# A change to a kernel

A Trainium2 kernel in raw Bass. Each change is traced through the code before it is run; then its result is given, and at the end why.

## The inputs

From the reference program:

~~~python
D_MODEL = 1024
BATCH = 1
SEQ = 512
DEPTH = 2
CTX_LEN = 256
GRID_W = 64
Q_BLOCK = 128
RET_CHUNK = 128
ROPE_BASE = 10000.0
NORM_EPS = 1e-6
N_MOD = 6
RET_HEADS = 4
RET_DK = 128
RET_DV = 256
RET_DECAY_START = 5.0
RET_BWD_OFFSET = 0.5
MLA_HEADS = 8
MLA_Q_RANK = 256
MLA_KV_RANK = 256
MLA_NOPE = 64
MLA_ROPE = 32
MLA_V = 128
GQA_HEADS = 8
GQA_KV_HEADS = 2
GQA_HD = 128
FFN_HIDDEN = ((8 * D_MODEL + 3 * 256 - 1) // (3 * 256)) * 256
RET_W = RET_HEADS * RET_DV
MLA_W = MLA_HEADS * MLA_V
GQA_W = GQA_HEADS * GQA_HD
N_BRANCH = 3
IN_SIZES = (
    RET_HEADS * RET_DK,
    RET_HEADS * RET_DK,
    RET_W,
    RET_W,
    MLA_Q_RANK,
    MLA_KV_RANK,
    MLA_ROPE,
    GQA_W,
    GQA_KV_HEADS * GQA_HD,
    GQA_KV_HEADS * GQA_HD,
    N_BRANCH * D_MODEL,
)
IN_DIM = sum(IN_SIZES)
kernel_name = 'hybrid_ret_mla_gqa_dit_trunk'
_drawn_inputs = setup_inputs
def setup_inputs(seed: int = 0) -> dict:
    key = jax.random.key(seed)
    ks = jax.random.split(key, 22)
    f32 = jnp.float32
    D = D_MODEL
    def normal(k, shape, s=1.0):
        return jax.random.normal(k, shape, f32) * s
    def dense(k, shape, fan_in, gain=1.0):
        return jax.random.normal(k, shape, f32) * (gain * fan_in ** -0.5)
    def norm_gain(k, shape):
        return 1.0 + 0.02 * jax.random.normal(k, shape, f32)
    return {
        'x': normal(ks[0], (BATCH, SEQ, D)),
        'c': normal(ks[1], (BATCH, D)),
        'ctx': normal(ks[2], (BATCH, CTX_LEN, D)),
        'c_ctx': normal(ks[3], (D,)),
        'w_mod': dense(ks[4], (DEPTH, D, N_MOD * D), D, 0.5),
        'b_mod': normal(ks[5], (DEPTH, N_MOD * D), 0.02),
        'g_mix': norm_gain(ks[6], (DEPTH, D)),
        'w_in': dense(ks[7], (DEPTH, D, IN_DIM), D),
        'g_mla_q': norm_gain(ks[8], (DEPTH, MLA_Q_RANK)),
        'g_mla_kv': norm_gain(ks[9], (DEPTH, MLA_KV_RANK)),
        'w_mla_qb': dense(ks[10], (DEPTH, MLA_Q_RANK, MLA_HEADS * (MLA_NOPE + MLA_ROPE)), MLA_Q_RANK),
        'w_mla_kvb': dense(ks[11], (DEPTH, MLA_KV_RANK, MLA_HEADS * (MLA_NOPE + MLA_V)), MLA_KV_RANK),
        'g_gqa_q': norm_gain(ks[12], (DEPTH, GQA_HD)),
        'g_gqa_k': norm_gain(ks[13], (DEPTH, GQA_HD)),
        'w_ret_o': dense(ks[14], (DEPTH, RET_W, D), RET_W),
        'w_mla_o': dense(ks[15], (DEPTH, MLA_W, D), MLA_W),
        'w_gqa_o': dense(ks[16], (DEPTH, GQA_W, D), GQA_W),
        'w_out': dense(ks[17], (DEPTH, D, D), D),
        'g_ffn': norm_gain(ks[18], (DEPTH, D)),
        'w_ffn_in': dense(ks[19], (DEPTH, D, 2 * FFN_HIDDEN), D),
        'w_ffn_out': dense(ks[20], (DEPTH, FFN_HIDDEN, D), FFN_HIDDEN),
        'g_final': norm_gain(ks[21], (D,)),
    }
def setup_inputs(seed=0):
    import zlib
    import numpy as np
    out = dict(_drawn_inputs(seed))
    spreads = {}
    factors = {'g_mix': 8.0,
     'g_mla_q': 8.0,
     'g_mla_kv': 8.0,
     'w_mla_qb': 2.944,
     'g_gqa_q': 8.0,
     'g_gqa_k': 8.0,
     'g_ffn': 6.684,
     'g_final': 2.743}
    for name, (base, spread) in spreads.items():
        noise = np.random.default_rng([zlib.crc32(name.encode()), seed]).standard_normal(out[name].shape)
        drawn = base * np.exp(spread * noise) if base else spread * noise
        out[name] = jnp.asarray(drawn.astype(out[name].dtype))
    for name, factor in factors.items():
        out[name] = (out[name] * factor).astype(out[name].dtype)
    return out
~~~

## The kernel

This version passes the check below. Parts that the changes do not touch are left out, as marked.

~~~python
from contextlib import ExitStack
import numpy as np
import concourse.bass as bass
from concourse import mybir
F32 = mybir.dt.float32
F32R = mybir.dt.float32r
ALU = mybir.AluOpType
ACT = mybir.ActivationFunctionType
AX = mybir.AxisListType
P = 128
D = 1024
LAT = 512
CTX = 256
TOK = LAT + CTX
DEPTH = 2
KT = D // P
# ... lines 17 to 26 left out
GROUPS = [(0, 8), (8, 8), (16, 6)]
N_MOD = 6
# ... lines 29 to 31 left out
CH = KT * P
# ... lines 33 to 50 left out
DEC2 = LAT + P
DEC = DEC1 + DEC2
def add(a, b, times=1):
    out = dict(a)
    for name, n in b.items():
        out[name] = out.get(name, 0) + n * times
    return out
PLAIN = {"e_hi": 1}
VECTOR = {"m_in": 1, "m_prod": 1, "m_row": 1, "m_fold": 1, "m_add": 1}
GATED = {"chunk": 1, "free0": 1, "g_out": 1}
VALUES = {"vt": 1, "vt_hi": 1, "vt_lo": 1}
ROPED = {"v_c": 1, "v_s": 2, "v_full": 1, "v_hi": 1, "v_lo": 1}
NORMED = {"v_stat": 1, "v_std": 1, "v_rstd": 1, "v_norm": 1}
LAG = {"s_rinv": 1, "s_pn": 1, "t_ready": 2, "t_hi": 2, "t_lo": 2, "y_ready": 2, "y_hi": 2, "y_lo": 2}
def attention(nq, first=0, last=0):
    out = {name: nq for name in ("s_ready", "s_max", "s_nm", "s_exp")}
    for name, lag in LAG.items():
        out[name] = (nq // 2 if name[0] == "y" else nq) + lag * (last - first)
    return out
def total(*parts):
    out = {}
    for part in parts:
        out = add(out, part)
    return out
def plan():
    phases, now = [], {"f_lo": 2, "y_lo": 1, "m_add": 1}
    def phase(kind, layer, turns, per, once=(), **args):
        nonlocal now
        once = dict(once)
        phases.append(dict(kind=kind, layer=layer, turns=turns, per=per, base=dict(now), once=once, **args))
        now = add(add(now, once), per, turns)
    for layer in range(DEPTH):
# ... lines 83 to 88 left out
        if layer == 0:
            phase("squares", layer, 0, {}, squares, nt=TOK)
            phase("mod", layer, 0, {}, {"m_prod": 4, "m_row": 4, "m_fold": 1, "m_add": 1})
        phase("mods", layer, 0, {}, {"mod": 1 + layer}, gains=range(1 + layer))
        summed = {"sq_used": 1, "n_std": 1, "n_rstd": 1, "n_diag": 1, "n_bc": 1}
        if layer:
            phase("summed", layer, 0, {}, summed, nt=TOK)
        phase("norm", layer, 0, {}, norm, nt=TOK, first=True)
        phase("mla_in", layer, 0, {}, total(
            {"chunk": 6, "free0": 3, "free1": 2, "v_stat": 2, "v_std": 2, "v_rstd": 2,
             "v_norm": 4, "v_hi": 5, "v_lo": 5, "tab": 1}, ROPED))
        head = total({"chunk": 2, "free0": 3, "k_ready": 1}, PLAIN, PLAIN, ROPED)
        att = attention(nq)
        phase("mla_first", layer, 0, {}, total(head, head, GATED, attention(nq, first=1)), nt=nt)
        phase("mla", layer, MLA_HEADS // 2 - 1, total(head, GATED, head, GATED, att, att), nt=nt)
        phase("mla_last", layer, 0, {}, total(GATED, attention(nq, last=1)), nt=nt)
        nmod = 1 - layer
        merge = total({"chunk": 2, "free0": 1, "free1": 1, "mg_add": 2, "g_in": 2, "g_sig": 2}, *[VECTOR] * (2 * nmod))
        phase("merge", layer, KT // 2, add(merge, {"mg_add": -2}), nt=nt, first=True, nmod=nmod, j0=2 * KT,
              g0=NGATE * layer)
        phase("gqa_in", layer, 0, {}, total(
            {"tab": 1}, *[total({"chunk": 2, "free0": 1, "free1": 1}, VALUES, ROPED, NORMED)] * GQA_KV))
        query = total({"chunk": 1, "free0": 1}, NORMED, ROPED)
        phase("gqa_first", layer, 0, {}, total(query, query, GATED, GATED, attention(nq, first=1)), nt=nt)
        phase("gqa", layer, GQA_HEADS // 2 - 1, total(query, query, *[GATED] * 4, att, att), nt=nt)
        phase("gqa_last", layer, 0, {}, total(GATED, GATED, attention(nq, last=1)), nt=nt)
        phase("merge", layer, KT // 2, merge, nt=nt, first=False, nmod=nmod, j0=3 * KT, g0=NGATE * layer + KT)
        phase("ret", layer, RET_HEADS, total(
            {"chunk": 6, "free0": 4, "free1": 4, "dec": 1, "rs_ready": units, "rs_sd": units,
             "rs_hi": units, "rs_lo": units, "rs_used": units, "v_stat": 1, "v_std": 1, "v_rstd": 1,
             "y_sq": 2, "v_full": 2, "v_hi": 2, "v_lo": 2}, ROPED, ROPED, VALUES), nt=nt)
        phase("merge", layer, KT // 2, merge, nt=nt, first=False, nmod=nmod, j0=4 * KT, g0=NGATE * layer + 2 * KT)
        phase("z", layer, 0, {}, {"z_hi": KT, "z_lo": KT}, nt=nt)
        phase("zero", layer, 0, {}, {"o_acc": 2})
        sums = {"o_sq": 2, "o_acc": 2}
        phase("out", layer, KT // 2, total({"chunk": 2, "free0": 1, "free1": 1}, sums, *[VECTOR] * (2 * nmod)),
              nt=nt, kt=KT, mod=2, nmod=nmod, j0=5 * KT, home=0, sums=True)
        if layer == 0:
            phase("mods", layer, 0, {}, {"mod": 1}, gains=(1,))
        phase("summed", layer, 0, {}, summed, nt=nt)
        phase("norm", layer, 0, {}, norm, nt=nt, first=False)
        for g, (t0, n) in enumerate(GROUPS):
            phase("ffn", layer, n // 2, {"chunk": 4, "free0": 2, "free1": 2, "f_hi": 2, "f_lo": 2},
                  nt=nt, paired=g == 0)
            nmod = 2 - 2 * layer
            last = g == len(GROUPS) - 1
            if last:
                phase("zero", layer, 0, {}, {"o_acc": 2})
            phase("out", layer, KT // 2, total({"chunk": 2, "free0": 1, "free1": 1}, sums if last else {},
                                               *[VECTOR] * (2 * nmod)),
                  nt=nt, kt=n, mod=5, nmod=nmod, j0=2 * KT * g, home=1, sums=last)
    phase("summed", DEPTH - 1, 0, {}, summed, nt=LAT)
    phase("final", DEPTH - 1, 0, {}, {}, nt=LAT)
    return phases, now
PHASES, TOTALS = plan()
NCHUNK = TOTALS["chunk"]
class At:
    def __init__(self, ph, i=0, end=False):
        self.base, self.per, self.i = ph["base"], ph["per"], i
        if end:
            self.base, self.i = add(add(ph["base"], ph["once"]), ph["per"], ph["turns"]), 0
    def v(self, name, k=0):
        per = self.per.get(name, 0)
        at = self.base.get(name, 0) + k
        return at + self.i * per if per else at
    def slot(self, k):
        return (self.base.get("chunk", 0) + k) % 2
    def half(self, k):
        return (self.base.get("chunk", 0) + k) // 2 + 1 + self.i * (self.per.get("chunk", 0) // 2)
class Tiles:
    def __init__(self, at, ka, nq, first):
        self.at, self.ka, self.nq, self.first = at, ka, nq, first
    def v(self, name, m):
        n = self.nq // 2 if name[0] == "y" else self.nq
        return self.at.v(name, self.ka * n + m + 1 + (0 if self.first else LAG.get(name, 0)))
    def steps(self, last):
        return self.nq + (3 if last else 0)
    def has(self, m):
        return m < self.nq and (m >= 0 or not self.first)
    def prob(self, m):
# ... lines 169 to 179 left out
def build(nc, a):
    ctx = ExitStack()
    with ctx:
# ... lines 183 to 185 left out
        def sem(name):
            if name not in sems:
                sems[name] = ctx.enter_context(nc.semaphore(name))
            return sems[name]
        at = (nc.sbuf_base + 31) // 32 * 32
# ... lines 191 to 193 left out
        at = (nc.sbuf_base + 31) // 32 * 32
        early = nc.alloc_sbuf_tensor_at("early", [P, EARLY, CH], F32, offset=at)
        hh, hl = sb("hh", [P, KT, TOK], F32R), sb("hl", [P, KT, TOK], F32R)
        at = (nc.sbuf_base + 31) // 32 * 32
        yh, yl = sb("yh", [P, KT, TOK], F32R), sb("yl", [P, KT, TOK], F32R)
        side = nc.alloc_sbuf_tensor_at("side", [P, KT, TOK], F32, offset=at)
        raw = sb("raw", [P, 2, CH])
        wh, wl = sb("wh", [P, 2, CH], F32R), sb("wl", [P, 2, CH], F32R)
# ... lines 202 to 206 left out
        prob = sb("prob", [P, 4, TOK])
        pth, ptl = sb("pth", [P, 6, 2 * P], F32R), sb("ptl", [P, 6, 2 * P], F32R)
        rope = sb("rope", [P, 2, LAT])
        at = (nc.sbuf_base + 31) // 32 * 32
        fence = sb("fence", [P, DEC + 8])
        dec = nc.alloc_sbuf_tensor_at("dec", [P, DEC], F32, offset=at)
# ... lines 213 to 220 stand in the diff
        bmod = sb("bmod", [P, DEPTH, N_MOD * KT])
        cvec, csil = sb("cvec", [P, KT, 2]), sb("csil", [P, KT, STRIP])
        sel = sb("sel", [P, 2])
        mods = sb("mods", [P, DEPTH, N_MOD * KT, 2])
# ... lines 225 to 231 left out
        BANK = LAT
        def home(kind, i, k=0):
# ... lines 234 to 246 left out
        ROW = 5 * BANK
# ... lines 248 to 258 left out
        def _(sp):
# ... lines 260 to 263 left out
            for j in range(EARLY):
                sp.dma_start(early[:, j, :], a["wmod"][j]).then_inc(sem(f"early{j // 4}"), 16)
# ... lines 266 to 272 left out
        def _(act):
            def split(at, k):
                s = at.slot(k)
                act.wait_ge(sem(f"raw_in{s}"), at.half(k) * 16)
                used = at.v("chunk", k - 1)
                if not isinstance(used, int) or used > 0:
                    act.wait_ge(sem("product"), used)
                act.activation(wh[:, s, :], raw[:, s, :], ACT.Copy).then_inc(sem("w_hi"), 1)
            def plain(at, kc, slot, dst, rows=P, nt=TOK):
                act.wait_ge(sem("product"), at.v("chunk", kc + 1))
# ... lines 283 to 287 left out
            def roped(at, kc, kv, kf, slot, dst, rows, r0, nt, scale=1.0, before=lambda: None):
                act.wait_ge(sem("product"), at.v("chunk", kc + 1))
# ... lines 290 to 327 left out
            def gate_out(at, kc, f, kg, nt):
                act.wait_ge(sem("product"), at.v("chunk", kc + 1))
# ... lines 330 to 332 left out
                if nt > LAT:
                    stage, row = prob[:, 3, 0:nt], gate_row(out)
                    act.activation(stage, pair(0)[:, 0:nt], ACT.Copy).then_inc(sem("free0"), 1)
                else:
                    stage = side[:, 0:2, LAT:TOK]
                    row = gate_row(out)[:, 0:LAT].rearrange("p (a n) -> p a n", a=2)
                    act.activation(stage, pair(0)[:, 0:nt].rearrange("p (a n) -> p a n", a=2), ACT.Copy).then_inc(
                        sem("free0"), 1)
                act.wait_ge(sem("free0"), at.v("free0", f + 1))
                act.dma_start(row, stage).then_inc(sem("g_out"), 16)
            def mla_head(at, c0, f0, kp, kg, par, nt, gated=True, query=True):
                q, gs, k, v = mla_steps(nt // P)
                iq, ig, ik = mla_order(gated and query)
                def fill(n):
# ... lines 347 to 350 left out
                    if query and n == q:
                        act.wait_ge(sem("product"), at.v("chunk", c0 + iq + 1))
                        act.wait_ge(sem("v_lo"), at.v("v_lo", kp))
                        act.activation(tmp[:, 0, 0:nt], pair(0)[:, 0:nt], ACT.Copy).then_inc(sem("free0"), 1)
# ... lines 355 to 368 left out
            def gqa_query(at, c0, f0, kq, kg, par, nt, layer, gated=True, query=True):
# ... lines 370 to 372 left out
                def fill(n):
# ... lines 374 to 379 left out
                    if query and n == qs[-1]:
                        act.wait_ge(sem("product"), at.v("chunk", c0 + 1))
                        act.wait_ge(sem("v_lo"), at.v("v_lo", kq))
                        act.activation(tmp[:, 0, 0:nt], pair(0)[:, 0:nt], ACT.Copy, scale=gains[:, col:col + 1])
                        act.activation(tmp[:, 2, 0:nt], pair(0)[:, 0:nt], ACT.Square).then_inc(sem("free0"), 1)
# ... lines 385 to 388 left out
                    if query and n == 3:
                        act.wait_ge(sem("v_full"), at.v("v_full", kq + 1))
                        act.activation(queries[par][0][:, 0:nt], tmp[:, 0, 0:nt], ACT.Copy).then_inc(
                            sem("v_hi"), 1)
                    for j, x in enumerate((a, b)):
# ... lines 394 to 401 stand in the diff
                act.activation(tmp[:, 2, (km % 2) * P:(km % 2 + 1) * P], ps[:, ROW:ROW + P],
                               ACT.Copy).then_inc(sem("m_row"), 1)
            def root(at, n, dst, src):
                if at.v("chunk") < NCHUNK:
                    split(at, 1)
# ... lines 407 to 409 left out
            def square(t, i, k, nt):
                act.wait_ge(sem(f"free{k}"), t.v(f"free{k}", 1))
                act.wait_ge(sem("o_acc"), t.v("o_acc", k - 1))
                act.activation(tmp[:, k:k + 1, 0:nt], xz[:, bass.ds(2 * i + k, 1), 0:nt],
# ... lines 414 to 426 left out
            for ph in PHASES:
                kind, layer, at, end = ph["kind"], ph["layer"], At(ph), At(ph, end=True)
                nt, turns = ph.get("nt"), ph["turns"]
                if kind == "mod":
                    for g in range(EARLY // 4):
                        act.wait_ge(sem("m_prod"), g + 1)
                        act.activation(prob_f[:, g * BANK:(g + 1) * BANK], ps[:, (4 + g) * BANK:(5 + g) * BANK],
                                       ACT.Copy).then_inc(sem("m_row"), 1)
# ... lines 435 to 455 left out
                elif kind == "mla_in":
# ... lines 457 to 459 left out
                    for j, (nt_j, which) in enumerate(((TOK if layer < DEPTH - 1 else LAT, 0), (TOK, 1))):
                        for k in range(RKT):
                            if j + k:
                                split(at, 2 * j + k + 1)
                            act.wait_ge(sem("product"), at.v("chunk", 2 * j + k + 1))
# ... lines 465 to 488 left out
                elif kind in ("mla", "gqa"):
                    head, scale = heads(ph)
                    nf, ng = (4, 1) if kind == "mla" else (3, 2)
                    with act.Fori(0, turns) as i:
                        t = At(ph, i)
                        for k in range(2):
                            attend(t, k, nt, scale(1 - k), home(kind, i, k + 1),
                                   head(t, 3 * k, nf * k, k, ng * k, k))
                elif kind in ("mla_last", "gqa_last"):
                    head, scale = heads(ph)
                    attend(at, 0, nt, scale(1), home(kind, MLA_HEADS // 2 - 1, 1),
                           head(at, 0, 0, 0, 0, 0, query=False), last=True)
                elif kind == "gqa_in":
                    act.wait_ge(sem("free1"), at.v("free1"))
                    act.dma_start(rope[:, :, :], a["rope"][0]).then_inc(sem("tab_in"), 16)
                    for j in range(GQA_KV):
                        split(at, 2 * j + 1)
                        act.wait_ge(sem("product"), at.v("chunk", 2 * j + 1))
                        act.wait_ge(sem("v_lo"), at.v("v_lo", j))
                        act.activation(tmp[:, 0, :], pair(0)[:, :], ACT.Copy)
                        act.activation(tmp[:, 1, :], pair(0)[:, :], ACT.Square).then_inc(sem("free0"), 1)
                        split(at, 2 * j + 2)
                        act.wait_ge(sem("product"), at.v("chunk", 2 * j + 2))
                        act.activation(prob[:, 0, :], pair(1)[:, :], ACT.Copy).then_inc(sem("free1"), 1)
# ... lines 513 to 515 left out
                        act.wait_ge(sem("v_full"), at.v("v_full", j + 1))
                        act.activation(keys[j][0][:, :], tmp[:, 0, :], ACT.Copy).then_inc(sem("v_hi"), 1)
                elif kind == "merge":
                    def load_gate(t, k, j):
                        act.dma_start(tmp[:, k, 0:nt], gate_row(j)[:, 0:nt]).then_inc(sem("g_in"), 16)
# ... lines 521 to 528 stand in the diff
                            if not (last and k):
                                act.wait_ge(sem(f"free{1 - k}"), t.v(f"free{1 - k}", k))
                                load_gate(t, 1 - k, 2 * i + (ph["g0"] + k + 1))
                            if ph["nmod"]:
# ... lines 533 to 538 stand in the diff
                    turn(turns - 1, last=True)
                elif kind == "ret":
                    act.wait_ge(sem("free1"), at.v("free1"))
                    split(at, 1)
                    def turn(i, last=False):
                        t = At(ph, i)
                        act.dma_start(dec[:, :], a["dec"][bass.ds(i, 1)].rearrange("a p n -> (a p) n")).then_inc(
                            sem("dec_in"), 16)
                        act.wait_ge(sem("v_lo"), t.v("v_lo"))
                        for e in range(2):
                            if e:
                                split(t, 2)
                            act.wait_ge(sem("product"), t.v("chunk", e + 1))
                            act.activation(prob[:, e, :], pair(e)[:, :], ACT.Copy).then_inc(sem(f"free{e}"), 1)
                        split(t, 3)
                        act.wait_ge(sem("product"), t.v("chunk", 3))
                        act.activation(tmp[:, 0, 0:nt], pair(0)[:, 0:nt], ACT.Copy).then_inc(sem("free0"), 1)
# ... lines 556 to 561 left out
                        for e in range(2):
                            act.wait_ge(sem("product"), t.v("chunk", 5 + e))
# ... lines 564 to 570 left out
                        for u in range(units):
# ... lines 572 to 575 left out
                            act.activation(pth_f[:, (u % 3) * LAT:(u % 3) * LAT + w], prob[:, u % 3, 0:w],
                                           ACT.Copy).then_inc(sem("rs_hi"), 1)
                        act.wait_ge(sem("rs_used"), t.v("rs_used", units))
                        for e in range(2):
                            act.activation((tmp[:, 0, 0:nt], prob[:, 2, 0:nt])[e], pair(e)[:, 0:nt],
                                           ACT.Square).then_inc(sem("y_sq"), 1)
                        if not last:
                            split(t, 7)
                        act.wait_ge(sem("v_stat"), t.v("v_stat", 1))
                        act.activation(prob[:, 2, 0:nt], pair(AUX)[:, 0:nt], ACT.Sqrt, bias=eps[:, :],
                                       scale=1.0 / RET_DV).then_inc(sem("v_std"), 1)
                        for e in range(2):
                            act.wait_ge(sem("v_full"), t.v("v_full", 3 + e))
                            act.activation(yh[:, bass.ds(2 * i + e, 1), 0:nt], prob[:, e, 0:nt],
                                           ACT.Copy).then_inc(sem("v_hi"), 1)
                    with act.Fori(0, turns - 1) as i:
                        turn(i)
                    turn(turns - 1, last=True)
                elif kind == "z":
                    act.wait_ge(sem("mg_add"), at.v("mg_add"))
                    for t in range(KT + 2):
                        if t < KT:
                            act.activation(yh[:, t, 0:nt], xz[:, t, 0:nt], ACT.Copy).then_inc(sem("z_hi"), 1)
                        if t >= 2:
                            act.wait_ge(sem("z_lo"), at.v("z_lo", t - 1))
# ... lines 601 to 618 stand in the diff
                                split(At(ph, i), k + 1)
                                square(At(ph, i), i, k, nt)
                        split(At(ph, turns - 1), 1)
                        for k in range(2):
                            square(At(ph, turns - 1), turns - 1, k, nt)
                elif kind == "ffn":
                    def turn(i, paired=False):
                        t = At(ph, i)
                        for k in range(2):
                            if not paired or k:
                                split(t, 2 * k + 1)
                            act.wait_ge(sem("product"), t.v("chunk", 2 * k + 1))
                            act.wait_ge(sem("free1"), t.v("free1", k - 1))
                            act.activation(tmp[:, k, 0:nt], pair(0)[:, 0:nt], ACT.Silu).then_inc(sem("free0"), 1)
                            split(t, 2 * k + 2)
                            act.wait_ge(sem("free1"), t.v("free1", k + 1))
                            act.activation(yh[:, bass.ds(2 * i + k, 1), 0:nt], prob[:, k, 0:nt],
                                           ACT.Copy).then_inc(sem("f_hi"), 1)
                    if ph["paired"]:
                        turn(0, paired=True)
                    with act.Fori(1 if ph["paired"] else 0, turns) as i:
                        turn(i)
# ... lines 641 to 646 left out
        def _(dve):
            def split(at, k):
                s = at.slot(k)
                dve.wait_ge(sem("w_hi"), at.v("chunk", k + 1))
                dve.tensor_tensor(wl[:, s, :], raw[:, s, :], wh[:, s, :].bitcast(F32), ALU.subtract).then_inc(
                    sem("w_lo"), 1)
# ... lines 653 to 721 left out
            def mla_head(at, c0, f0, kp, kg, par, nt, gated=True, query=True):
                q, gs, k, v = mla_steps(nt // P)
                iq, ig, ik = mla_order(gated and query)
                def fill(n):
                    if query and n == 0:
                        split(at, c0 + 1)
                    if query and n == q + 1:
                        dve.wait_ge(sem("free0"), at.v("free0", f0 + iq + 1))
# ... lines 730 to 742 left out
            def gqa_query(at, c0, f0, kq, kg, par, nt, gated=True, query=True):
                nq = nt // P
                qs, a, b = gqa_steps(nq)
                def fill(n):
# ... lines 747 to 752 left out
                    if query and n == 2:
                        dve.wait_ge(sem("free0"), at.v("free0", f0 + 1))
# ... lines 755 to 771 left out
            def mod_add(at, km, layer, j):
                dve.wait_ge(sem("m_fold"), at.v("m_fold", km + 1))
                dve.tensor_tensor(mods[:, layer, bass.ds(j, 1), :], ps[:, FOLD[km % 2]:FOLD[km % 2] + 2].unsqueeze(1),
                                  bmod[:, layer, bass.ds(j, 1)].unsqueeze(2).to_broadcast([P, 1, 2]),
                                  ALU.add).then_inc(sem("m_add"), 1)
# ... lines 777 to 783 left out
            for ph in PHASES:
                kind, layer, at = ph["kind"], ph["layer"], At(ph)
                nt, turns = ph.get("nt"), ph["turns"]
                g0 = layer * G_LAYER
                if kind == "mod":
                    dve.wait_ge(sem("m_fold"), 1)
                    dve.tensor_tensor(mods[:, 0, 0:EARLY, :], ps[:, 0:2 * EARLY].rearrange("p (j u) -> p j u", u=2),
                                      bmod[:, 0, 0:EARLY].unsqueeze(2).to_broadcast([P, EARLY, 2]),
                                      ALU.add).then_inc(sem("m_add"), 1)
                elif kind == "mods":
                    dve.wait_ge(sem("m_add"), at.v("m_add"))
# ... lines 795 to 899 left out
                elif kind == "merge":
                    with dve.Fori(0, turns) as i:
                        t = At(ph, i)
                        for k in range(2):
                            split(t, k + 1)
                            dve.wait_ge(sem("g_sig"), t.v("g_sig", k + 1))
                            dve.wait_ge(sem("product"), t.v("chunk", k + 1))
# ... lines 907 to 910 left out
                            if not ph["first"]:
                                dve.wait_ge(sem(f"free{k}"), t.v(f"free{k}", 1))
                                dve.tensor_tensor(z, z, prob[:, k:k + 1, 0:nt], ALU.add).then_inc(sem("mg_add"), 1)
                                dve.wait_ge(sem("mg_add"), t.v("mg_add", k + 1))
                            if ph["nmod"]:
                                mod_add(t, k, 0, 2 * i + (ph["j0"] + k))
                elif kind == "ret":
                    split(at, 1)
                    def turn(i, last=False):
                        t = At(ph, i)
                        for k in range(2, 4):
                            split(t, k)
                        dve.wait_ge(sem("vt_hi"), t.v("vt_hi", 1))
                        dve.tensor_tensor(vl_f[:, :], ps[:, 5 * BANK:8 * BANK], vh_f[:, :].bitcast(F32),
                                          ALU.subtract).then_inc(sem("vt_lo"), 1)
                        split(t, 4)
                        roped(t, (0, 0), 0, 0, 2, qh, ql, 0, nt)
                        split(t, 5)
                        roped(t, (1, 1), 1, 1, 2, kh, kl, 0, TOK)
                        split(t, 6)
                        units = 8 if nt > LAT else 6
                        dve.wait_ge(sem("dec_in"), t.v("dec", 1) * 16)
                        for u in range(units):
                            w = LAT if u < 6 else CTX
                            d0 = (3 * P - P * u if u < 4 else DEC1 + P - P * (u - 4) if u < 6
                                  else 3 * P - P * (u - 6))
                            dve.wait_ge(sem("rs_ready"), t.v("rs_ready", u + 1))
                            if u >= 3:
                                dve.wait_ge(sem("rs_lo"), t.v("rs_lo", u - 2))
                            dve.tensor_tensor(prob[:, u % 3, 0:w], ps[:, (4 + u % 3) * BANK:(4 + u % 3) * BANK + w],
                                              dec[:, d0:d0 + w], ALU.mult).then_inc(sem("rs_sd"), 1)
                        if not last:
                            split(t, 7)
                        for e in range(2):
                            dve.wait_ge(sem("y_sq"), t.v("y_sq", e + 1))
                            dve.tensor_tensor(prob[:, e, 0:nt], pair(e)[:, 0:nt], tmp[:, 1 + e, 0:nt],
                                              ALU.mult).then_inc(sem(f"free{e}"), 1)
                        dve.wait_ge(sem("v_std"), t.v("v_std", 1))
                        dve.reciprocal(prob[:, 2, 0:nt], prob[:, 2, 0:nt]).then_inc(sem("v_rstd"), 1)
                        dve.wait_ge(sem("v_rstd"), t.v("v_rstd", 1))
                        for e in range(2):
                            dve.wait_ge(sem(f"free{e}"), t.v(f"free{e}", 4))
                            dve.tensor_tensor(prob[:, e, 0:nt], prob[:, e, 0:nt], prob[:, 2, 0:nt],
                                              ALU.mult).then_inc(sem("v_full"), 1)
                        for e in range(2):
                            dve.wait_ge(sem("v_full"), t.v("v_full", 3 + e))
                            dve.wait_ge(sem("v_hi"), t.v("v_hi", 3 + e))
                            dve.tensor_tensor(yl[:, bass.ds(2 * i + e, 1), 0:nt], prob[:, e:e + 1, 0:nt],
                                              yh[:, bass.ds(2 * i + e, 1), 0:nt].bitcast(F32),
                                              ALU.subtract).then_inc(sem("v_lo"), 1)
# ... lines 961 to 969 left out
                elif kind == "out":
                    dve.wait_ge(sem("m_add"), at.v("m_add"))
# ... lines 972 to 975 left out
                    def turn(i, last=False):
                        t = At(ph, i)
                        for k in range(2):
                            if not (last and k == 1):
                                split(t, k + 1)
                            if ph["nmod"] == 2:
                                mod_add(t, 2 * k, ph["home"], 4 * i + (ph["j0"] + 2 * k))
                            dve.wait_ge(sem("product"), t.v("chunk", k + 1))
                            for u, (r0, r1) in enumerate(ranges(nt)):
                                m = ph["mod"] * KT + k
                                scalar = mods[:, layer, bass.ds(2 * i + m, 1), u:u + 1].rearrange("p a b -> p (a b)")
                                ins = dve.scalar_tensor_tensor(
                                    out=xz[:, bass.ds(2 * i + k, 1), r0:r1], in0=pair(k)[:, r0:r1].unsqueeze(1),
                                    scalar=scalar, in1=xz[:, bass.ds(2 * i + k, 1), r0:r1], op0=ALU.mult, op1=ALU.add)
                            ins.then_inc(sem(f"free{k}"), 1)
                            if ph["nmod"]:
                                km = (k + 1) * ph["nmod"] - 1
                                mod_add(t, km, ph["home"], 2 * ph["nmod"] * i + (ph["j0"] + km))
# ... lines 994 to 1000 left out
                elif kind == "ffn":
                    def turn(i, paired=False):
                        t = At(ph, i)
                        for k in range(2):
                            if not paired or k:
                                split(t, 2 * k + 1)
                            split(t, 2 * k + 2)
                            dve.wait_ge(sem("free0"), t.v("free0", k + 1))
                            dve.wait_ge(sem("product"), t.v("chunk", 2 * k + 2))
                            dve.wait_ge(sem("f_lo"), t.v("f_lo", k - 1))
                            dve.tensor_tensor(prob[:, k, 0:nt], pair(1)[:, 0:nt], tmp[:, k, 0:nt],
                                              ALU.mult).then_inc(sem("free1"), 1)
# ... lines 1013 to 1023 left out
        def _(pool):
# ... lines 1025 to 1035 left out
            for k in range(2):
                pool.memset(mark[:, k:k + 1], 0.0).then_inc(sem("f_lo"), 1)
            pool.memset(mark[:, 2:3], 0.0).then_inc(sem("y_lo"), 1)
            pool.memset(mark[:, 3:4], 0.0).then_inc(sem("m_add"), 1)
            for ph in PHASES:
                kind, layer, at = ph["kind"], ph["layer"], At(ph)
                nt, turns = ph.get("nt"), ph["turns"]
                if kind == "zero":
                    pool.wait_ge(sem("product"), at.v("chunk"))
                    for h in range(2):
                        pool.memset(prob[:, 3, h * TOK // 2:(h + 1) * TOK // 2], 0.0).then_inc(sem("o_acc"), 1)
# ... lines 1047 to 1072 left out
                elif kind == "ffn":
                    with pool.Fori(0, turns) as i:
                        t = At(ph, i)
                        for k in range(2):
                            pool.wait_ge(sem("f_hi"), t.v("f_hi", k + 1))
                            pool.tensor_tensor(yl[:, bass.ds(2 * i + k, 1), 0:nt], prob[:, k:k + 1, 0:nt],
                                               yh[:, bass.ds(2 * i + k, 1), 0:nt].bitcast(F32), ALU.subtract).then_inc(
                                sem("f_lo"), 1)
        @block.tensor
        def _(pe):
# ... lines 1083 to 1087 left out
            def project(at, kc, slot, kfree, mov, kts, nt, cut, rows=P, kt0=0, ktn=None, done=True, piece=False, late={}):
# ... lines 1089 to 1091 left out
                pe.wait_ge(sem("w_lo"), at.v("chunk", kc + 1))
# ... lines 1093 to 1102 left out
            def project_pair(at, nt):
# ... lines 1104 to 1106 left out
                pe.wait_ge(sem("w_lo"), at.v("chunk", 2))
                for kt in range(KT):
                    pe.wait_ge(sem("n_lo"), at.v("n_lo", kt + 1 - KT))
# ... lines 1110 to 1119 left out
            whole = lambda kt: slice(kt * P, (kt + 1) * P)
# ... lines 1121 to 1126 left out
            def attend(at, ka, par, nt, fill=lambda n: None, std=None, first=False, last=False):
                c = Tiles(at, ka, nt // P, first)
                for n in range(c.steps(last)):
# ... lines 1130 to 1148 left out
                    if c.has(m):
# ... lines 1150 to 1152 left out
                        for s in range(c.span(m)):
                            ins = pe.transpose(ps[:, TRANS + s * P:TRANS + (s + 1) * P],
                                               prob[:, c.prob(m), s * P:(s + 1) * P], ident[:, :])
# ... lines 1156 to 1165 left out
                    ins = three([(ps[:, OUTS:OUTS + 2 * P], None)],
                                [v[:, vpar, (v0 + s) * P:(v0 + s + 1) * P] for v in (vh, vl)],
                                [lambda c, x=x: x[:, s, :] for x in (pth, ptl)], s == 0, s == st - 1)
                ins.then_inc(sem("y_ready"), 1)
            def strip(col, kt, x):
# ... lines 1171 to 1180 stand in the diff
                pe.wait_ge(sem("m_add"), at.v("m_add", km - 1))
                pe.matmul(ps[:, FOLD[km % 2]:FOLD[km % 2] + 2], tmp[:, 2, (km % 2) * P:(km % 2 + 1) * P],
                          sel[:, :], start=True, stop=True).then_inc(sem("m_fold"), 1)
            def gate(at, kc, f, steps, n, nt):
                if n in steps:
                    j, w = steps.index(n), KT // len(steps)
                    project(at, kc, 0, None if j else f, H, w, nt, whole, kt0=j * w, ktn=KT,
                            done=j == len(steps) - 1)
            def mla_head(at, c0, f0, kp, nt, gated=True, query=True):
# ... lines 1190 to 1193 left out
                def fill(n):
                    if query and n == q:
                        project(at, c0 + iq, 0, f0 + iq, R[0], RKT, nt, whole)
                    if gated:
                        gate(at, c0 + ig, f0 + ig, gs, n, nt)
                    if query and n == k:
                        pe.wait_ge(sem("free0"), at.v("free0", fk))
                        pe.wait_ge(sem("w_lo"), at.v("chunk", ck + 1))
                        for kt in range(RKT):
                            ins = three([(pair(0)[0:MLA_NOPE, r0:r1], (r0, r1)) for r0, r1 in ranges(TOK)],
                                        [w[:, s, kt * 256:kt * 256 + MLA_NOPE] for w in (wh, wl)],
                                        [lambda c, x=x: x(kt, c) for x in R[1]], kt == 0, kt == RKT - 1)
                        ins.then_inc(sem("k_ready"), 1)
                    if query and n == v:
                        pe.wait_ge(sem("free0"), at.v("free0", fk + 1))
                        for tt in range(TOK // P):
                            for kt in range(RKT):
                                ins = three([(pair(0)[:, tt * P:(tt + 1) * P], None)],
                                            [x(kt, (tt * P, (tt + 1) * P)) for x in R[1]],
# ... lines 1213 to 1216 left out
            def gqa_query(at, c0, f0, kq, nt, gated=True, query=True):
                qs, a, b = gqa_steps(nt // P)
                ca, fa = c0 + query, f0 + query
                def fill(n):
                    if query and n in qs:
                        gate(at, c0, f0, qs, n, nt)
                    if query and n == 2:
                        pe.wait_ge(sem("free0"), at.v("free0", f0 + 1))
# ... lines 1225 to 1239 left out
            for ph in PHASES:
                kind, layer, at = ph["kind"], ph["layer"], At(ph)
                nt, turns = ph.get("nt"), ph["turns"]
                if kind == "mod":
                    for g in range(EARLY // 4):
# ... lines 1245 to 1248 left out
                        ins.then_inc(sem("m_prod"), 1)
                    pe.wait_ge(sem("m_row"), EARLY // 4)
# ... lines 1251 to 1253 left out
                    ins.then_inc(sem("m_fold"), 1)
# ... lines 1255 to 1293 left out
                elif kind in ("mla", "gqa"):
                    head = heads(ph)
                    nf = 4 if kind == "mla" else 3
                    with pe.Fori(0, turns) as i:
# ... lines 1298 to 1302 left out
                elif kind in ("mla_last", "gqa_last"):
                    pe.wait_ge(sem("v_lo"), at.v("v_lo"))
                    attend(at, 0, 1, nt, heads(ph)(at, 0, 0, 0, query=False), last=True)
                elif kind == "gqa_in":
                    pe.wait_ge(sem("m_add"), at.v("m_add"))
                    for j in range(GQA_KV):
                        project(at, 2 * j, 0, j, H, KT, TOK, whole)
                        if j:
                            pe.wait_ge(sem("vt_lo"), at.v("vt_lo", j))
                        project(at, 2 * j + 1, 1, j, H, KT, TOK, whole)
                        pe.wait_ge(sem("free0"), at.v("free0", j + 1))
                        stats(at, tmp, (1,), TOK, j)
                        pe.wait_ge(sem("free1"), at.v("free1", j + 1))
                        for tt in range(TOK // P):
                            ins = pe.transpose(pair(1)[:, tt * P:(tt + 1) * P], prob[:, 0, tt * P:(tt + 1) * P],
                                               ident[:, :])
                        ins.then_inc(sem("vt"), 1)
                elif kind == "merge":
                    with pe.Fori(0, turns) as i:
                        t = At(ph, i)
                        for k in range(2):
                            if k == 0:
                                pe.wait_ge(sem("v_lo"), at.v("v_lo"))
                                pe.wait_ge(sem("y_lo"), at.v("y_lo"))
                            for r in range(2):
# ... lines 1328 to 1334 stand in the diff
                        t = At(ph, i)
                        for e in range(2):
                            project(t, e, e, 0, H, KT, TOK, whole)
                        project(t, 2, 0, 1, H, KT, nt, whole)
                        pe.wait_ge(sem("v_std"), t.v("v_std"))
                        pe.wait_ge(sem("v_lo"), t.v("v_lo"))
                        pe.wait_ge(sem("free1"), t.v("free1", 1))
                        for tt in range(TOK // P):
                            for e in range(2):
                                c0 = 5 * BANK + (2 * tt + e) * P
                                ins = pe.transpose(ps[:, c0:c0 + P], prob[:, e, tt * P:(tt + 1) * P], ident[:, :])
                        ins.then_inc(sem("vt"), 1)
                        project(t, 3, 1, 1, H, KT, TOK, whole)
                        project(t, 4, 0, 2, H, KT, nt, whole)
                        project(t, 5, 1, 2, H, KT, nt, whole)
# ... lines 1350 to 1378 left out
                        for r0, r1 in ranges(nt):
                            for e, x in enumerate((tmp[:, 0, r0:r1], prob[:, 2, r0:r1])):
                                ins = pe.matmul(pair(AUX)[:, r0:r1], ones[:, :], x, start=e == 0, stop=e == 1)
                        ins.then_inc(sem("v_stat"), 1)
                elif kind == "out":
                    name, kts = ("z_lo" if ph["mod"] == 2 else "f_lo"), ph["kt"]
                    pe.wait_ge(sem(name), at.v(name, 1 - kts))
                    late = {kt: (name, at.v(name, kt + 1 - kts)) for kt in range(1, kts)}
                    with pe.Fori(0, turns) as i:
                        t = At(ph, i)
                        for k in range(2):
                            for r in range(2):
                                project(t, k, k, None if r else 0, Y, kts // 2, nt, whole, kt0=r * kts // 2, ktn=kts,
                                        done=r == 1, late=late)
# ... lines 1393 to 1401 stand in the diff
                            mod_fold(t, 3)
                elif kind == "ffn":
                    def turn(i, paired=False):
                        t = At(ph, i)
                        for k in range(2):
                            if paired and k == 0:
                                project_pair(t, nt)
                            else:
                                for j in range(2):
                                    project(t, 2 * k + j, j, k, H, KT, nt, whole)
                    if ph["paired"]:
                        turn(0, paired=True)
                    with pe.Fori(1 if ph["paired"] else 0, turns) as i:
                        turn(i)
# ... lines 1416 to 1440 left out
def stream_of(w):
    out = np.zeros((NCHUNK, P, CH), np.float32)
    n = 0
    def put(m, at=0, step=P):
        nonlocal n
        kt, cols = m.shape[0] // P, m.shape[1]
# ... lines 1447 to 1455 left out
    for layer in range(DEPTH):
# ... lines 1457 to 1466 left out
        def merge(name):
# ... lines 1468 to 1535 left out
~~~

## The check

Each version is built for the chip and then run in the instruction-level simulator with its race detector on. The run must end, and the outputs must be finite and agree with the reference within bounds. A version can fail by a data race, a semaphore race, a deadlock, NaN or inf, wrong values, a read of memory that it has not written, or a refusal by the build. The simulator fills memory that was never written with NaN and refuses most reads of bytes that still belong to an earlier tile.

## Change 1, to the kernel above

~~~diff
--- before.py
+++ after.py
@@ -213,8 +213,11 @@
         k2h = nc.alloc_sbuf_tensor_at("k2h", [P, TOK], F32R, offset=at)
         k2l = nc.alloc_sbuf_tensor_at("k2l", [P, TOK], F32R, offset=at + 4 * TOK)
         mraw = nc.alloc_sbuf_tensor_at("mraw", [P, CH], F32, offset=at)
+        prob_f = prob[:, :, :].rearrange("p a b -> p (a b)")
+        def rows_of(ph):
+            x0 = 2 * TOK if ph["kind"] == "merge" else 0
+            return mraw[:, :], prob_f[:, x0:x0 + CH]
         keys, queries = ((kh, kl), (k2h, k2l)), ((qh, ql), (q2h, q2l))
-        prob_f = prob[:, :, :].rearrange("p a b -> p (a b)")
         ident, ones = sb("ident", [P, P]), sb("ones", [P, P])
         eps = sb("eps", [P, 1])
         gains = sb("gains", [P, NGAIN])
@@ -394,8 +397,8 @@
                         if gated and n == x[-1]:
                             gate_out(at, ca + j, f0 + query + j, kg + j, nt)
                 return fill
-            def mod_load(j):
-                act.dma_start(mraw[:, :], a["wmod"][bass.ds(j, 1)].rearrange("a p n -> (a p) n")).then_inc(
+            def mod_load(ph, km, j):
+                act.dma_start(rows_of(ph)[km % 2], a["wmod"][bass.ds(j, 1)].rearrange("a p n -> (a p) n")).then_inc(
                     sem("m_in"), 16)
             def mod_row(at, km):
                 act.wait_ge(sem("m_prod"), at.v("m_prod", km + 1))
@@ -521,8 +524,8 @@
                     def turn(i, last=False):
                         t = At(ph, i)
                         for k in range(2):
-                            if ph["nmod"]:
-                                mod_load(2 * i + (ph["j0"] + k))
+                            if ph["nmod"] and not (last and k):
+                                mod_load(ph, k + 1, 2 * i + (ph["j0"] + k + 1))
                             split(t, k + 1)
                             act.wait_ge(sem("g_in"), t.v("g_in", k + 1) * 16)
                             act.activation(tmp[:, k, 0:nt], tmp[:, k, 0:nt], ACT.Sigmoid).then_inc(sem("g_sig"), 1)
@@ -533,6 +536,8 @@
                                 mod_row(t, k)
                     act.wait_ge(sem("g_out"), at.v("g_out") * 16)
                     act.wait_ge(sem("v_lo"), at.v("v_lo"))
+                    if ph["nmod"]:
+                        mod_load(ph, 0, ph["j0"])
                     load_gate(at, 0, ph["g0"])
                     with act.Fori(0, turns - 1) as i:
                         turn(i)
@@ -601,18 +606,24 @@
                             load_x(xspill if layer else a["xT"], t - 2)
                 elif kind == "out":
                     if at.v("chunk") + 2 * turns < NCHUNK:
-                        with act.Fori(0, turns) as i:
+                        nmod = ph["nmod"]
+                        row0 = ph["j0"] + ph["home"] * N_MOD * KT
+                        def turn(i, last=False):
                             t = At(ph, i)
                             for k in range(2):
-                                for km in range(k * ph["nmod"], (k + 1) * ph["nmod"]):
-                                    mod_load(2 * ph["nmod"] * i + (ph["j0"] + ph["home"] * N_MOD * KT + km))
-                                    if km == k * ph["nmod"]:
-                                        split(t, k + 1)
+                                split(t, k + 1)
+                                for km in range(k * nmod, (k + 1) * nmod):
+                                    if not (last and km == 2 * nmod - 1):
+                                        mod_load(ph, km + 1, 2 * nmod * i + (row0 + km + 1))
                                     mod_row(t, km)
-                                if not ph["nmod"]:
-                                    split(t, k + 1)
                                 if ph["sums"]:
                                     square(t, i, k, nt)
+                        if nmod:
+                            mod_load(ph, 0, row0)
+                            act.wait_ge(sem("f_lo"), at.v("f_lo"))
+                        with act.Fori(0, turns - 1) as i:
+                            turn(i)
+                        turn(turns - 1, last=True)
                     else:
                         with act.Fori(0, turns - 1) as i:
                             for k in range(2):
@@ -1171,10 +1182,10 @@
                 r0 = kt % NSTRIP * STRIP
                 return pe.matmul(ps[r0:r0 + STRIP, col:col + P], csil[:, kt, :], x, start=kt < NSTRIP,
                                  stop=kt >= KT - NSTRIP)
-            def mod_row(at, km):
+            def mod_row(at, km, ph):
                 pe.wait_ge(sem("m_in"), at.v("m_in", km + 1) * 16)
                 for kt in range(KT):
-                    ins = strip(ROW, kt, mraw[:, whole(kt)])
+                    ins = strip(ROW, kt, rows_of(ph)[km % 2][:, whole(kt)])
                 ins.then_inc(sem("m_prod"), 1)
             def mod_fold(at, km):
                 pe.wait_ge(sem("m_row"), at.v("m_row", km + 1))
@@ -1328,7 +1339,7 @@
                                 project(t, k, k, None if r else 0, Y, KT // 2, nt, whole, kt0=r * KT // 2, ktn=KT,
                                         done=r == 1)
                                 if ph["nmod"]:
-                                    (mod_fold if r else mod_row)(t, k)
+                                    mod_fold(t, k) if r else mod_row(t, k, ph)
                 elif kind == "ret":
                     units = 8 if nt > LAT else 6
                     with pe.Fori(0, turns) as i:
@@ -1393,9 +1404,9 @@
                                 if ph["nmod"] == 2:
                                     if k + r:
                                         mod_fold(t, 2 * k + r - 1)
-                                    mod_row(t, 2 * k + r)
+                                    mod_row(t, 2 * k + r, ph)
                                 elif ph["nmod"] and r == 0:
-                                    mod_row(t, k)
+                                    mod_row(t, k, ph)
                             if ph["nmod"] == 1:
                                 mod_fold(t, k)
                         if ph["nmod"] == 2:
~~~

### Trace

1. The diff, hunk by hunk.
- Allocation: `prob_f` moves up, and `rows_of(ph)` returns two row buffers, `mraw` and `prob_f[:, x0:x0 + CH]`. x0 is 2·768 = 1536 in `merge` and 0 otherwise.
- `mod_load(ph, km, j)`: the DMA targets buffer `km % 2`. Its semaphore is still `m_in`, +16.
- Activation `merge` turn: load k+1 is started at step k, except at the last step of the last turn.
- Before the `merge` loop: load 0 is started after the `g_out` and `v_lo` waits.
- Activation `out`: load 0 comes first, then a wait on `f_lo`. Load km+1 is started before `mod_row(t, km)`, and the last turn is peeled off.
- Tensor `mod_row` takes `ph` and reads `rows_of(ph)[km % 2]`.
- Three tensor call sites pass `ph`.

2. Bounds and shapes. CH = 8·128 = 1024 and `prob_f` has 4·768 = 3072 columns. The merge buffer is 1536..2559, which is all of `prob[:, 2]` and 256 columns of `prob[:, 3]`. The out buffer is 0..1023, which is `prob[:, 0]` and 256 columns of `prob[:, 1]`. Both are F32 like `mraw`, so `strip` gets the same operand type. No allocation grows.

3. Row numbers. The first merge has j0 = 16. The prologue loads row 16, turn 0 loads 16+1 and 16+2, and turn 3 loads 16+6+1 = 23 and then nothing: eight rows, 16..23. The layer-0 `out` with nmod 1 has j0 = 40: 40, then 41, 42 up to 47. In the FFN out with g = 0, row0 = 48 and nmod = 2. Turn 0 loads 49, 50, 51, 52, and turn 3 loads 61, 62, 63 and omits the load at km = 3. That is 16 rows. For g = 2 the last row is 95 = 2·48 − 1. The number of `m_in` increments per phase is unchanged, which closes the counts.

4. Does the parity agree between writer and reader? Turns hold 2 or 4 loads, so a load issued as km+1 = 2 or 4 goes to buffer 0. The reader in the next step or turn uses km = 2 or 0, also buffer 0. It agrees.

5. Can a load overwrite a row still being read? Load km+1 replaces row km−1. Activation `mod_row(t, km-1)` already waited `sem("m_prod"), at.v("m_prod", km)`, and the tensor engine increments `m_prod` on the last strip of that row. So the read is finished. Across phases, the preceding activation `mod_row` gives the same wait. Closed by `act.wait_ge(sem("m_prod"), at.v("m_prod", km + 1))`.

6. Does the merge row in `prob` meet another use? DVE in merge uses `prob[:, k:k + 1, 0:nt]` with k = 0 or 1, so columns 0..1535, disjoint. The wide gate copy stages in `prob[:, 3, 0:nt]` and a DMA reads it. The first load into `prob` is load 1, inside turn 0, after `act.wait_ge(sem("g_out"), at.v("g_out") * 16)`. After `ret`, the last DVE reads of `prob[:, 2]` precede its `v_lo` increments, and activation waits `v_lo`. The last attention copies its transposes in lines partly left out, so that edge cannot be read in full.

7. Does the out row meet another use? For the first `out`, DVE's last reads of `prob[:, 0:2]` are the merge additions that raise `mg_add`, and `z` on activation waits `at.v("mg_add")`. For FFN outs, Pool reads `prob[:, k:k + 1, 0:nt]` and increments `f_lo`. Activation waits `sem("f_lo"), at.v("f_lo")` before turn 0's load into `prob`. Load 0, issued earlier, goes to `mraw`. The sums accumulator `prob[:, 3]` starts at 2304, beyond 1023. After the phase, the next `ffn` writes `prob[:, k]` on DVE after `product`. Tensor matmuls start and complete in program order, so the last row read is over. Closed.

8. Does the order of activation waits form a cycle? In FFN out turn 0, activation does `split(t, 1)`, starts load 1, then waits for `m_prod` of row 0. The tensor engine's row 0 needs load 0, issued in the prologue. Its fold 0 needs `m_row`, which activation gives after that row. Load 2 then follows. At the last turn `km == 3` has no load but row 3 was loaded at km = 2. No wait points forward to a load not yet issued.

9. How does the tensor engine tell that row km has landed? It runs `pe.wait_ge(sem("m_in"), at.v("m_in", km + 1) * 16)`. In the first merge, with base b, rows 0 and 1 need 16(b+1) and 16(b+2). Before the change, load km was issued only after activation had passed `m_prod` for row km−1, so at most one load was in flight.

10. Now the activation stream is: load 0 (+16 on `m_in`), `load_gate`, load 1 (+16 on `m_in`). Does anything between them wait for load 0? `load_gate(at, 0, ph["g0"])` only issues a DMA. `turn(0)` starts with `mod_load(ph, k + 1, ...)`, and `split` and the `g_in` wait come after it. Nothing orders load 1 behind load 0's completion.

11. Middle trip, turn 2, k = 0 (km index 4 of the phase): activation has waited `m_prod` for row 3, then starts load 5. Load 4 was issued one step earlier, before row 3 was waited for. The last `m_in` wait proved complete is row 3's. Loads 4 and 5 can both be outstanding while the tensor engine waits for 16(b+5). The last trip, k = 0, likewise overlaps loads 6 and 7.

12. Could the shared issuing queue order the increments? The DMA page of the Trainium skill says completion is not FIFO per issuing engine. A semaphore collects increments from up to 16 SDMA engines, so two DMAs in flight on one semaphore can let the first one's wait pass on the second one's increments. With 12 from load 0 and 4 from load 1 the count reads b·16 + 16, and the matmul may read `mraw` while four shares have not landed. The kernel's own chunk stream is different: it waits `sem(f"raw_in{s}")`, one semaphore per slot. `g_in` shares one semaphore, but each next gate load follows the wait for the previous one. `m_in` has neither protection.

13. The same overlap stands in `out`: load 0, `f_lo`, `split`, load 1. None of these waits on `m_in` or on `m_prod` of row 0. The fault is not limited to the merge prologue.

14. Weighing. Rows, parity, buffer reuse and the cycle check close. What remains is a wait on `m_in` that increments of two unordered DMAs can meet. It is first met in the first layer-0 `merge`, where loads 0 and 1 are issued together. The unlanded bytes of `mraw` or `prob` would be a data race as a consequence, but the ambiguous semaphore wait comes before that read. The forecast is a semaphore race on `m_in`. The remaining doubt is whether the detector treats DMAs of one queue as completing in order.

Verdict before the run: it fails with a semaphore race (chance of passing: 17 in 100).

### Result

The version failed with a semaphore race.

~~~text
SemaphoreRace: PE (I-10298) waits for semaphore $143 m_in >= 16, which can be met by Activation (I-615) (incremented it to 16) and also by Activation (I-630) (incremented it to 32): on hardware the wait may pass after either.
~~~

## Trying a fix

Steps 10 to 12 found this fault: I-615 and I-630 match the first merge's loads 0 and 1, whose increments take m_in to 16 and 32, and PE's wait >= 16 can be met by either. Each row buffer needs its own semaphore; that also cures step 13's `out`.

~~~diff
--- before.py
+++ after.py
@@ -400,5 +400,5 @@
             def mod_load(ph, km, j):
                 act.dma_start(rows_of(ph)[km % 2], a["wmod"][bass.ds(j, 1)].rearrange("a p n -> (a p) n")).then_inc(
-                    sem("m_in"), 16)
+                    sem(f"m_in{km % 2}"), 16)
             def mod_row(at, km):
                 act.wait_ge(sem("m_prod"), at.v("m_prod", km + 1))
@@ -1184,5 +1184,6 @@
                                  stop=kt >= KT - NSTRIP)
             def mod_row(at, km, ph):
-                pe.wait_ge(sem("m_in"), at.v("m_in", km + 1) * 16)
+                rows = (at.base.get("m_in", 0) + km) // 2 + 1 + at.i * (at.per.get("m_in", 0) // 2)
+                pe.wait_ge(sem(f"m_in{km % 2}"), rows * 16)
                 for kt in range(KT):
                     ins = strip(ROW, kt, rows_of(ph)[km % 2][:, whole(kt)])
~~~

Each phase loads 8 or 16 rows, so every base is even and the halved count matches each buffer's loads. Load km+1 follows Activation's `m_prod` wait for row km-1, hence PE's wait on that same semaphore. One more semaphore is needed. The remaining risk is a data race hidden so far, where a row in `prob` meets a use in left-out lines of attention or norm. Chance of passing: 84 in 100.

The patched version passed the check.

The pass confirms that one semaphore per row buffer removes the ambiguous wait in `merge` and in `out`; the patched version was not run on a chip. The patch cures the fault and gives up no overlap: two loads may still be in flight, one per buffer. The risk seen in left-out attention and norm lines was a guess, and the check found no data race there.

## Why change 1 failed

The rule that decides the case is the message's, and the DMA page of the Trainium skill supports it: a DMA counts to 16 through engines that finish independently, so two in flight on one semaphore can fill each other's count. By that page a chip could be harmed too, since `strip` could read unlanded weights; this was not run.

Before the change, activation called `mod_load` for a row and then `mod_row`, which waited on `m_prod` for that row before the next load was issued. That kept a single load in flight.

The trace in hindsight. The forecast was right, by the real cause. Steps 10 and 12 decided it, and they hold. Step 6 left one edge open, on left-out attention lines about `prob`. The patched version keeps the same `prob` row buffers and passed, which settles that doubt for the simulator only. Step 14's doubt, whether the detector treats one queue's DMAs as ordered, is settled by the message: it accepts either increment.

To carry over. When a change prefetches into a second buffer, check whether the next DMA on the same semaphore is ordered after the wait for the previous one, or after that one's completion. If it is ordered after neither and the wait does not count it, the wait is ambiguous. A semaphore and count for each buffer in flight cures this and keeps both loads in flight; issuing the next DMA later, or waiting for the count of both, would also remove the ambiguity.
